# Cross phase: router logits computed expert-major in one PSUM bank, copied to SBUF and turned back to token rows, with the semaphore counts and weight load that go with it

A Trainium2 kernel in raw Bass, reviewed for correctness before it was run.

## The reference

~~~python
import jax, jax.numpy as jnp
from jax import lax
import numpy as np
D_MODEL = 1024
BATCH = 1
SEQ = 512
DEPTH = 1
MEM_LEN = 256
ATT_HEADS = 16
ATT_KV_HEADS = 4
ATT_HEAD_DIM = 64
WINDOW = 128
HG_HEADS = 8
HG_DK = 128
HG_DV = D_MODEL // HG_HEADS
HG_CHUNK = 64
X_HEADS = 4
X_HEAD_DIM = D_MODEL // X_HEADS
N_GROUPS = 4
EXPERTS_PER_GROUP = 8
N_EXPERTS = N_GROUPS * EXPERTS_PER_GROUP
TOP_K = 2
EXPERT_FF = 512
EPS = 1e-6
NEG_BIG = -1e30
F_FLOOR = 1e-30
ATT_Q = ATT_HEADS * ATT_HEAD_DIM
ATT_KV = ATT_KV_HEADS * ATT_HEAD_DIM
HG_K = HG_HEADS * HG_DK
HG_V = HG_HEADS * HG_DV
IN_WIDTHS = (ATT_Q, ATT_KV, ATT_KV, HG_K, HG_K, HG_V, HG_V, D_MODEL, D_MODEL)
P_IN = ATT_Q + 2 * ATT_KV + 2 * HG_K + 2 * HG_V + 2 * D_MODEL
kernel_name = "hybrid_swa_sink_hgrn2_gated_merge_hier_moe"
def rms_norm(x, g):
    xf = x.astype(jnp.float32)
    y = xf * lax.rsqrt(jnp.mean(xf * xf, axis=-1, keepdims=True) + EPS)
    return (y * g.astype(jnp.float32)).astype(x.dtype)
def sliding_window_attention(q, k, v, sinks):
    B, S = q.shape[0], q.shape[1]
    nb = S // WINDOW
    G = ATT_HEADS // ATT_KV_HEADS
    f32 = jnp.float32
    qb = q.reshape(B, nb, WINDOW, ATT_KV_HEADS, G, ATT_HEAD_DIM).astype(f32)
    kb = k.reshape(B, nb, WINDOW, ATT_KV_HEADS, ATT_HEAD_DIM).astype(f32)
    vb = v.reshape(B, nb, WINDOW, ATT_KV_HEADS, ATT_HEAD_DIM).astype(f32)
    def with_prev(t):
        prev = jnp.pad(t[:, :-1], ((0, 0), (1, 0), (0, 0), (0, 0), (0, 0)))
        return jnp.concatenate([prev, t], axis=2)
    kk, vv = with_prev(kb), with_prev(vb)
    s = jnp.einsum('bnqhgd,bnshd->bnhgqs', qb, kk) * (ATT_HEAD_DIM ** -0.5)
    qi = jnp.arange(WINDOW)[:, None]
    kj = jnp.arange(2 * WINDOW)[None, :]
    dist = qi + WINDOW - kj
    blk = jnp.arange(nb)[:, None, None]
    valid = (dist >= 0) & (dist < WINDOW) & ((blk > 0) | (kj >= WINDOW))
    s = jnp.where(valid[None, :, None, None], s, NEG_BIG)
    sink = sinks.astype(f32).reshape(ATT_KV_HEADS, G)[None, None, :, :, None, None]
    m = jnp.maximum(jnp.max(s, axis=-1, keepdims=True), sink)
    p = jnp.where(valid[None, :, None, None], jnp.exp(s - m), 0.0)
    denom = jnp.sum(p, axis=-1, keepdims=True) + jnp.exp(sink - m)
    o = jnp.einsum('bnhgqs,bnshd->bnqhgd', p / denom, vv)
    return o.reshape(B, S, ATT_Q)
def hgrn2_chunkwise(q, k, logf, v):
    B, S = q.shape[0], q.shape[1]
    nc = S // HG_CHUNK
    def to_chunks(t):
        return t.reshape(B, nc, HG_CHUNK, HG_HEADS, t.shape[-1]).transpose(1, 0, 3, 2, 4)
    causal = jnp.tril(jnp.ones((HG_CHUNK, HG_CHUNK), dtype=bool))
    def step(state, xs):
        qc, kc, gc, vc = xs
        b = jnp.cumsum(gc, axis=2)
        o_inter = jnp.einsum('bhtk,bhkv->bhtv', qc * jnp.exp(b), state)
        diff = b[:, :, :, None, :] - b[:, :, None, :, :]
        decay = jnp.where(causal[:, :, None], jnp.exp(jnp.minimum(diff, 0.0)), 0.0)
        a = jnp.einsum('bhtk,bhtsk,bhsk->bhts', qc, decay, kc)
        o_intra = jnp.einsum('bhts,bhsv->bhtv', a, vc)
        b_last = b[:, :, -1:, :]
        new_state = (jnp.exp(b_last[:, :, 0, :])[..., None] * state
                     + jnp.einsum('bhsk,bhsv->bhkv', kc * jnp.exp(jnp.minimum(b_last - b, 0.0)), vc))
        return new_state, o_inter + o_intra
    s0 = jnp.zeros((B, HG_HEADS, HG_DK, HG_DV), jnp.float32)
    _, o = lax.scan(step, s0, (to_chunks(q), to_chunks(k), to_chunks(logf), to_chunks(v)))
    return o.transpose(1, 0, 3, 2, 4).reshape(B, S, HG_HEADS, HG_DV)
def cross_attention(h, memn, w_q, w_kv, w_o):
    B, S = h.shape[0], h.shape[1]
    q = (h @ w_q).reshape(B, S, X_HEADS, X_HEAD_DIM)
    k, v = jnp.split(memn @ w_kv, 2, axis=-1)
    k = k.reshape(B, -1, X_HEADS, X_HEAD_DIM)
    v = v.reshape(B, -1, X_HEADS, X_HEAD_DIM)
    s = jnp.einsum('bqhd,bmhd->bhqm', q, k).astype(jnp.float32) * (X_HEAD_DIM ** -0.5)
    p = jax.nn.softmax(s, axis=-1)
    o = jnp.einsum('bhqm,bmhd->bqhd', p, v.astype(jnp.float32)).reshape(B, S, D_MODEL)
    return o.astype(h.dtype) @ w_o
def hierarchical_moe(h, w_router, b_router, w_gate_up, w_down):
    B, S, D = h.shape
    t = h.reshape(B * S, D)
    logits = (t @ w_router + b_router).astype(jnp.float32)
    g_prob = jax.nn.softmax(logits[:, :N_GROUPS], axis=-1)
    e_logits = logits[:, N_GROUPS:].reshape(-1, N_GROUPS, EXPERTS_PER_GROUP)
    g_top, g_idx = lax.top_k(g_prob, 1)
    e_in = jnp.take_along_axis(e_logits, g_idx[:, :, None], axis=1)[:, 0]
    e_top, e_idx = lax.top_k(e_in, TOP_K)
    e_w = jax.nn.softmax(e_top, axis=-1) * g_top
    eid = g_idx * EXPERTS_PER_GROUP + e_idx
    combine = jnp.sum(jax.nn.one_hot(eid, N_EXPERTS, dtype=jnp.float32) * e_w[..., None], axis=1)
    out = jnp.zeros((B * S, D), jnp.float32)
    for e in range(N_EXPERTS):
        gate, up = jnp.split(t @ w_gate_up[e], 2, axis=-1)
        y = (jax.nn.silu(gate) * up) @ w_down[e]
        out = out + combine[:, e:e + 1] * y.astype(jnp.float32)
    return out.astype(h.dtype).reshape(B, S, D)
def setup_inputs(seed: int = 0) -> dict:
    key = jax.random.key(seed)
    ks = jax.random.split(key, 20)
    n = jax.random.normal
    D = D_MODEL
    return {
        "x": n(ks[0], (BATCH, SEQ, D), jnp.float32),
        "mem": n(ks[1], (BATCH, MEM_LEN, D), jnp.float32),
        "mix_norm": 1.0 + 0.05 * n(ks[2], (DEPTH, D), jnp.float32),
        "w_in": n(ks[3], (DEPTH, D, P_IN), jnp.float32) * D ** -0.5,
        "b_in": 0.02 * n(ks[4], (DEPTH, P_IN), jnp.float32),
        "attn_sinks": 0.5 * n(ks[5], (DEPTH, ATT_HEADS), jnp.float32),
        "hg_lb_logits": 0.5 * n(ks[6], (DEPTH, HG_K), jnp.float32),
        "hg_out_norm": 1.0 + 0.05 * n(ks[7], (DEPTH, HG_DV), jnp.float32),
        "w_out": n(ks[8], (DEPTH, D, D), jnp.float32) * D ** -0.5,
        "cross_norm": 1.0 + 0.05 * n(ks[9], (DEPTH, D), jnp.float32),
        "mem_norm": 1.0 + 0.05 * n(ks[10], (D,), jnp.float32),
        "w_cq": n(ks[11], (DEPTH, D, D), jnp.float32) * D ** -0.5,
        "w_ckv": n(ks[12], (DEPTH, D, 2 * D), jnp.float32) * D ** -0.5,
        "w_co": n(ks[13], (DEPTH, D, D), jnp.float32) * D ** -0.5,
        "ffn_norm": 1.0 + 0.05 * n(ks[14], (DEPTH, D), jnp.float32),
        "w_router": n(ks[15], (DEPTH, D, N_GROUPS + N_EXPERTS), jnp.float32) * D ** -0.5,
        "b_router": 0.01 * n(ks[16], (DEPTH, N_GROUPS + N_EXPERTS), jnp.float32),
        "w_gate_up": n(ks[17], (DEPTH, N_EXPERTS, D, 2 * EXPERT_FF), jnp.float32) * D ** -0.5,
        "w_down": n(ks[18], (DEPTH, N_EXPERTS, EXPERT_FF, D), jnp.float32) * EXPERT_FF ** -0.5,
        "final_norm": 1.0 + 0.05 * n(ks[19], (D,), jnp.float32),
    }
def reference(x, mem, mix_norm, w_in, b_in, attn_sinks, hg_lb_logits, hg_out_norm, w_out,
              cross_norm, mem_norm, w_cq, w_ckv, w_co, ffn_norm, w_router, b_router,
              w_gate_up, w_down, final_norm):
    B, S = x.shape[0], x.shape[1]
    f32 = jnp.float32
    offs = [sum(IN_WIDTHS[:i + 1]) for i in range(len(IN_WIDTHS) - 1)]
    lb_soft = jax.nn.softmax(hg_lb_logits.astype(f32), axis=0)
    lb_all = jnp.cumsum(lb_soft, axis=0) - lb_soft[0]
    memn = rms_norm(mem, mem_norm)
    for l in range(DEPTH):
        h = rms_norm(x, mix_norm[l])
        proj = h @ w_in[l] + b_in[l]
        q_a, k_a, v_a, q_h, f_h, i_h, og_h, g_a, g_h = jnp.split(proj, offs, axis=-1)
        att = sliding_window_attention(
            q_a.reshape(B, S, ATT_HEADS, ATT_HEAD_DIM),
            k_a.reshape(B, S, ATT_KV_HEADS, ATT_HEAD_DIM),
            v_a.reshape(B, S, ATT_KV_HEADS, ATT_HEAD_DIM),
            attn_sinks[l])
        lb = lb_all[l].reshape(HG_HEADS, HG_DK)
        fpre = f_h.astype(f32).reshape(B, S, HG_HEADS, HG_DK)
        f_gate = lb + (1.0 - lb) * jax.nn.sigmoid(fpre)
        logf = jnp.log(jnp.maximum(f_gate, F_FLOOR))
        k_h = (1.0 - lb) * jax.nn.sigmoid(-fpre)
        qh = jax.nn.silu(q_h.astype(f32)).reshape(B, S, HG_HEADS, HG_DK)
        vh = i_h.astype(f32).reshape(B, S, HG_HEADS, HG_DV)
        o_h = hgrn2_chunkwise(qh, k_h, logf, vh)
        hg = rms_norm(o_h, hg_out_norm[l]).reshape(B, S, HG_V) * jax.nn.silu(og_h.astype(f32))
        mix = (jax.nn.sigmoid(g_a.astype(f32)) * att + jax.nn.sigmoid(g_h.astype(f32)) * hg).astype(x.dtype)
        x = x + mix @ w_out[l]
        x = x + cross_attention(rms_norm(x, cross_norm[l]), memn, w_cq[l], w_ckv[l], w_co[l])
        x = x + hierarchical_moe(rms_norm(x, ffn_norm[l]), w_router[l], b_router[l], w_gate_up[l], w_down[l])
    return rms_norm(x, final_norm)
_drawn_inputs = setup_inputs
def setup_inputs(seed=0):
    import zlib
    import numpy as np
    out = dict(_drawn_inputs(seed))
    spreads = {}
    factors = {'attn_sinks': 8.0,
     'cross_norm': 3.005,
     'mem_norm': 2.872,
     'ffn_norm': 2.717,
     'b_router': 6.891}
    for name, (base, spread) in spreads.items():
        noise = np.random.default_rng([zlib.crc32(name.encode()), seed]).standard_normal(out[name].shape)
        drawn = base * np.exp(spread * noise) if base else spread * noise
        out[name] = __import__('jax').numpy.asarray(drawn.astype(out[name].dtype))
    for name, factor in factors.items():
        out[name] = (out[name] * factor).astype(out[name].dtype)
    return out
~~~

## The kernel before

This version passed the check below.

Parts that the change does not touch are left out, as marked.

~~~python
import numpy as np
import concourse.bass as bass
from concourse import mybir
from concourse.alu_op_type import AluOpType as ALU
from contextlib import ExitStack
F32 = mybir.dt.float32
BF16 = mybir.dt.bfloat16
I32 = mybir.dt.int32
U32 = mybir.dt.uint32
ACT = mybir.ActivationFunctionType
AX = mybir.AxisListType
P = 128
SEQ, D, MEM = 512, 1024, 256
NT, MT, KC = SEQ // P, MEM // P, D // P
HEADS, KVH, HD = 16, 4, 64
NJ = 8
XH, XD = 4, 256
NG, EPG, NE, FF = 4, 8, 32, 512
EPS, NEG, FLOOR, BIG = 1e-6, -1e30, 1e-30, 1e38
LN_CUT = 2.0 ** -60
ATT_SCALE, X_SCALE = HD ** -0.5, XD ** -0.5
C_QA, C_KA, C_VA, C_QH, C_FH, C_IH, C_OG, C_GA, C_GH = 0, 1024, 1280, 1536, 2560, 3584, 4608, 5632, 6656
LN_EXP_SET = "natural_log_exp_and_others"
SLOTS = 64
NB = 7
WB = 3
LEVELS = 7
FAR_ROW = 2.0 ** 20
LATE = 2
EARLY, REST = 3, 512
SPLITS = NT * D // REST
PAIRS_OF = ((0, 1), (4, 6), (3, 5))
PAIR_AT = (0, 7, 15)
ITEMS = 22
VALUE_AT = 14
HALF_K, HALF_T = KC // 2, SEQ // 2
# ... lines 37 to 58 left out
def build_kernel(nc, x, mem, mix_norm, w_in, b_in, attn_sinks, hg_lb_logits, hg_out_norm, w_out, cross_norm,
                 mem_norm, w_cq, w_ckv, w_co, ffn_norm, w_router, b_router, w_gate_up, w_down, final_norm, out):
    with ExitStack() as whole:
        def sb(name, shape, dt=F32, ctx=whole):
            return ctx.enter_context(nc.sbuf_tensor(name, shape, dt))
        psum = [whole.enter_context(nc.psum_tensor(f"bank{i}", [P, 512], F32)) for i in range(8)]
# ... lines 65 to 89 left out
        weights_landed = {n: [whole.enter_context(nc.semaphore(f"{n}_landed{i}")) for i in range(WB)]
                          for n in ("gate_up_lo", "gate_up_hi", "down")}
        ring_landed = [whole.enter_context(nc.semaphore(f"ring_landed{q}")) for q in range(4)]
        mem_home, k_home = (nc.dram_tensor(n, (P, KC, MEM), F32, kind="Internal").ap() for n in ("mem_home", "k_home"))
        x_home = nc.dram_tensor("x_home", (P, NT, D), F32, kind="Internal").ap()
        x_away = whole.enter_context(nc.semaphore("x_away"))
        y_dram = nc.dram_tensor("expert_out", ((NE - LATE) * SLOTS, D), F32, kind="Internal").ap()
        x_kept = nc.dram_tensor("x_kept", (P, KC, SEQ), F32, kind="Internal").ap()
# ... lines 98 to 110 left out
        win_landed = [front_scope.enter_context(nc.semaphore(f"win_landed{i}")) for i in range(NB)]
# ... lines 112 to 130 left out
def setup_phase(nc, psum, v):
    g = v
    with ExitStack() as ctx:
        def sb(name, shape, dt=F32):
            return ctx.enter_context(nc.sbuf_tensor(name, shape, dt))
        def sem(name):
            return ctx.enter_context(nc.semaphore(name))
# ... lines 138 to 172 left out
        BLOCKS = KC + 4
        MEM_BANKS = (4, 5, 2, 3)
        @block.sync
        def _(sp):
# ... lines 177 to 186 left out
            sp.wait_ge(x_got, KC)
            sp.dma_start(g["x_kept"], x_t[:]).then_inc(x_spilled, 16)
            sp.wait_ge(mem_got, KC)
            sp.dma_start(g["mem_home"], mem_t[:]).then_inc(x_spilled, 16)
            cols = (C_FH, C_QH, C_IH, C_QA, C_OG, C_GA, C_GH)
            for q in (0, 1, 4, 6, 2, 3, 5):
                c = cols[q]
                sp.dma_start(g["slot_at"][q], columns(g["w_in"], 0, c)).then_inc(g["win_landed"][q], 16)
            sp.wait_ge(evac, KC)
            sp.dma_start(g["k_home"], k_mem).then_inc(x_spilled, 16)
            sp.wait_ge(x_spilled, 48)
        @block.scalar
        def _(act):
# ... lines 200 to 204 left out
            act.wait_ge(const, 8)
            def root(rows, n, cols, before):
                for t in range(n):
                    if before + t:
# ... lines 209 to 222 left out
            for k in range(KC):
                act.wait_ge(tr_x, k + 1)
                act.activation(x_t[:, k], psum[4 + k % 2][:], ACT.Copy).then_inc(x_got, 1)
        @block.gpsimd
        def _(pool):
# ... lines 228 to 270 left out
        def _(pe):
            def weights_in(n):
                pe.wait_ge(g["ring_landed"][n % 4], 16 * (n // 4 + 1))
                if n >= 4:
                    pe.wait_ge(evac, n - 3)
            def memory_keys(n):
                weights_in(n)
# ... lines 278 to 295 left out
            pe.wait_ge(rows_landed, 16 * len(row_loads))
            pe.transpose(psum[7][:, 0:101], small_rows[:], ident[0:101, 0:101]).then_inc(cols_tr, 1)
            memory_keys(0)
            spread_rstd(MT, 1)
# ... lines 300 to 324 left out
        def _(dve):
# ... lines 326 to 358 left out
            def keys_out(n):
                dve.wait_ge(mm_done, n + 1)
                dve.tensor_tensor(k_mem[:, n, :], psum[n % 4][:, 0:MEM], mem_rstd[:], ALU.mult).then_inc(evac, 1)
            keys_out(0)
            keys_out(1)
# ... lines 364 to 371 left out
            for q in range(2):
                n = KC + q
                dve.wait_ge(mm_done, n + 1)
                for u in range(2):
                    src = slice(u * HD, (u + 1) * HD)
                    for half in range(2):
                        last = dve.tensor_scalar(g["k_dup"][half * HD:(half + 1) * HD, 2 * q + u], psum[n % 4][src, :],
                                                 b[src, C_KA // P + q:C_KA // P + q + 1], None, ALU.add)
                last.then_inc(evac, 1)
            for q in range(2):
                n = KC + 2 + q
                dve.wait_ge(mm_done, n + 1)
                c = q * P
                dve.tensor_tensor(g["v_kv"][:, :, c:c + P], psum[n % 4][:].rearrange("p (t f) -> p t f", f=P),
                                  v_bias[:, c:c + P].unsqueeze(1).broadcast_to([P, NT, P]), ALU.add).then_inc(evac, 1)
def mixer_phase(nc, psum, g):
    ident, eps = g["ident"], g["eps"]
    with ExitStack() as ctx:
        def sb(name, shape, dt=F32, c=ctx):
            return c.enter_context(nc.sbuf_tensor(name, shape, dt))
        mix = g["mix"]
        with ExitStack() as inner:
            def t2(name, shape=(P, SEQ)):
                return [sb(f"{name}{i}", list(shape), c=inner) for i in range(2)]
            def sem(name):
                return inner.enter_context(nc.semaphore(name))
# ... lines 398 to 452 left out
            PROJ, MIX, BANKS_READ, Q_READ = 9, 22, 21, 15
# ... lines 454 to 472 left out
            def _(sp):
                win = g["w_in"][0].rearrange("(k p) f -> p k f", p=P)
                FREED = {0: 7, 1: None, 4: 14, 6: None, 2: 15, 5: 22, 3: None}
# ... lines 476 to 745 left out
            def _(act):
# ... lines 747 to 851 left out
                def memory_rows(n):
                    act.wait_ge(items, ITEMS * NJ + ITEMS + n + 1)
                    act.wait_ge(proj_done, NJ)
                    for t in range(MT):
                        rows = act.activation(g["v_mem"][:, t, n * P:(n + 1) * P], psum[n % 2][:, t * P:(t + 1) * P], ACT.Copy,
                                              scale=g["mem_r"][:, t:t + 1])
                    rows.then_inc(taken, 1)
                def decay(i, m, src):
                    act.wait_ge(dif, 8 * m + i + 1)
# ... lines 861 to 908 left out
            def _(dve):
# ... lines 910 to 1028 left out
                def piece(q, m, mp, k):
                    order.wait()
                    if q == 0:
                        dve.wait_ge(qk, m + 1)
                        dve.wait_ge(diag, m + 1)
                        for u in range(2):
                            own = slice(u * 64, (u + 1) * 64)
                            last = dve.tensor_tensor(aa[own, :, own], MX0[own, 0:NT * 64].rearrange("p (c t) -> p c t", t=64),
                                                     ident[own, own].unsqueeze(1).broadcast_to([64, NT, 64]), ALU.mult)
                        last.then_inc(ke_r, 1)
                        for i, (u, n) in enumerate(units):
# ... lines 1040 to 1094 left out
def cross_phase(nc, psum, g):
    ident, eps, mix = g["ident"], g["eps"], g["mix"]
    R = g["routing"]
    NR = NG + NE
    with ExitStack() as ctx:
        def sb(name, shape, dt=F32):
            return ctx.enter_context(nc.sbuf_tensor(name, shape, dt))
        def sem(name):
            return ctx.enter_context(nc.semaphore(name))
        def over(tile, width):
            return tile[:].rearrange("p k f -> p (k f)").rearrange("p (k t) -> p k t", t=width)
        x_t = sb("x_t", [P, KC, SEQ])
        h_rows, k_mem, v_mem, ring, x_rows = g["h_rows"], g["k_mem"], g["v_mem"], g["ring"], g["x_rows"]
        W1, W2 = g["weights"][1], g["weights"][2]
        W0 = g["weights"][0]
        hg, q_x, o_x = over(W1[0], SEQ), over(W1[1], SEQ), over(W2[2], SEQ)
        t_sums = [over(tile, HALF_T).rearrange("p (i k) t -> p i k t", i=4) for tile in (W0[0], W0[1], W1[0])]
        spare = over(W0[2], P)
        w_sums = [[spare[:, 12 * i + HALF_K * n:12 * i + HALF_K * (n + 1)] for n in range(3)] for i in range(2)]
        sq = o_x
        sc = [over(W2[0], MEM)[:, NT * i:NT * (i + 1)] for i in range(2)]
        pt = [over(W2[0], SEQ)[:, 2 * MT + MT * i:2 * MT + MT * (i + 1)] for i in range(2)]
        ln, r = sb("ln_c", [P, SEQ]), sb("r_c", [P, SEQ])
        mx, rs, den = (sb(n, [P, XH, NT]) for n in ("mx_c", "rs_c", "den_c"))
        w_r = sb("w_r", [P, KC, NR])
        gf_row = sb("gf_row", [P, D])
        squares, squares_v = r[:, 0:P], r[:, P:2 * P]
        ss = sb("ss_c", [P, NT, KC])
        mean_s, ln_s, r_s, a_s = (sb(n, [P, NT]) for n in ("mean_s", "ln_s", "r_s", "a_s"))
        ln_x, r_x, a_x, scale_x = (sb(n, [P, NT]) for n in ("ln_x", "r_x", "a_x", "scale_x"))
        PAIRS = KC // 2
        DENSE_ITEMS = 2 + 7 * (PAIRS - 1)
        TURNED = [0, 1] + [k for p in range(1, PAIRS) for k in (2 * p + 1, 2 * p)]
        def first_item(pair):
            return DENSE_ITEMS * (pair // PAIRS) + (2 + 7 * (pair % PAIRS - 1) if pair % PAIRS else 0)
        def items_of(pair):
            return first_item(pair + 1)
        def split_no(pair):
            return pair // PAIRS * (PAIRS - 1) + pair % PAIRS - 1
        landed = g["ring_landed"]
        mm_done, evac = sem("c_block_mm"), sem("c_block_read")
        hg_set, squared, sq_summed, mean_mm, rooted = (
            sem(n) for n in ("x_scaled", "x_squared", "squares_summed", "mean_mm", "rooted_c"))
        w_r_landed, x_back, gf_landed, w_r_set = sem("w_r_landed"), sem("x_back"), sem("gf_landed"), sem("w_r_scaled")
        scores, maxed, exped, normed, turned, rows, outs, taken = (
            sem(n) for n in ("x_scores", "x_max", "x_exp", "x_probs", "x_turned", "x_rows_s", "x_out", "x_taken"))
        x_steps = sem("x_steps")
        t_summed, w_summed = sem("token_sums"), sem("weight_sums")
        logits_mm, rt, r_exp, counts, back, back_got, back_got_v = (
            sem(n) for n in ("logits", "route_steps", "route_exp", "places", "turned_back", "x_rows_taken", "h_rows_taken"))
        sq_rows, root_s, scaled = sem("rows_squared"), sem("root_s"), sem("h_rows_scaled")
        consts = sem("route_consts")
        lg = ln[:, NT * NE:NT * NE + NT * NR].rearrange("p (t f) -> p t f", f=NR)
        gp, geq = sb("gp", [P, NT, NG]), sb("geq", [P, NT, NG])
        g1, m1, m2, t1 = (sb(n, [P, NT]) for n in ("g1", "m1", "m2", "t1"))
        e_in, eq, oh1, oh2 = (sb(n, [P, NT, EPG]) for n in ("e_in", "eq", "oh1", "oh2"))
        prod = r[:, 2 * P:3 * P].rearrange("p (t g e) -> p t g e", g=NG, e=EPG)
        sel1, sel2 = R["sel1"][:], R["sel2"][:]
        both = ln[:, 0:NT * NE].rearrange("p (t e) -> p t e", e=NE)
        rev = sb("rev", [P, EPG])
        ROUTE_EXP, ROUTE_CHOSEN = (3, 21), 24
        LOGITS = (psum[2], psum[3], psum[6], psum[7])
        block = ctx.enter_context(nc.Block())
        @block.sync
        def _(sp):
            def weights(pair):
                sp.wait_ge(mm_done, items_of(pair - 2))
                for n in (2 * pair, 2 * pair + 1):
                    src = columns((g["w_out"], g["w_cq"], g["w_co"])[n // KC], n % KC)
                    sp.dma_start(ring[:, n % 4], src).then_inc(landed[n % 4], 16)
            for pair in range(2, 6):
                weights(pair)
            load_chunk(sp, g, 0, 0, "gate_up_lo")
            for pair in range(6, 8):
                weights(pair)
            load_chunk(sp, g, 1, 1, "down")
            for pair in range(8, 10):
                weights(pair)
            load_chunk(sp, g, 0, 0, "gate_up_hi")
            sp.wait_ge(scores, XH)
            load_chunk(sp, g, 1, 1, "gate_up_hi")
            for pair in range(10, 12):
                weights(pair)
            load_chunk(sp, g, 2, 2, "gate_up_lo")
            sp.wait_ge(mm_done, items_of(3 * PAIRS - 1))
            load_chunk(sp, g, 1, 1, "gate_up_lo")
            sp.wait_ge(back_got, KC)
            sp.dma_start(g["x_home"], x_rows[:]).then_inc(g["x_away"], 16)
            load_chunk(sp, g, 0, 0, "down")
            load_chunk(sp, g, 2, 2, "gate_up_hi")
            load_chunk(sp, g, 2, 2, "down")
        @block.gpsimd
        def _(pool):
            pool.iota(rev[:], [[-1, EPG]], base=EPG, channel_multiplier=0,
                      allow_small_or_imprecise_dtypes=True).then_inc(consts, 1)
            def sums_of(pair):
                a, b = ring[:, 2 * pair % 4], ring[:, (2 * pair + 1) % 4]
                n = split_no(pair)
                s_1, s_2, s_4 = w_sums[pair % 2]
                low, high = slice(0, HALF_K), slice(HALF_K, KC)
                if pair >= 2:
                    pool.wait_ge(mm_done, items_of(pair - 2))
                for block in (2 * pair, 2 * pair + 1):
                    pool.wait_ge(landed[block % 4], 16 * (3 + block // 4 + 1))
                pool.tensor_tensor(s_1, b[:, low], b[:, high], ALU.add).then_inc(w_summed, 1)
                pool.wait_ge(w_summed, 4 * n + 1)
                pool.tensor_tensor(s_2, s_1, a[:, low], ALU.subtract).then_inc(w_summed, 1)
                pool.tensor_tensor(b[:, low], a[:, low], b[:, low], ALU.subtract).then_inc(w_summed, 1)
                pool.wait_ge(w_summed, 4 * n + 2)
                pool.tensor_tensor(s_4, a[:, high], s_2, ALU.subtract).then_inc(w_summed, 1)
            def add_squares(i):
                pool.wait_ge(squared, i + 1)
                if i > 1:
                    pool.wait_ge(sq_summed, i - 1)
                pool.tensor_tensor(sq[:, 0], sq[:, 0], sq[:, TURNED[i]], ALU.add).then_inc(sq_summed, 1)
            sums_of(1)
            add_squares(1)
# ... lines 1212 to 1217 left out
            for dense in range(1, 3):
                for pair in range(PAIRS * dense + 1, PAIRS * dense + PAIRS):
                    sums_of(pair)
        @block.tensor
        def _(pe):
            def block_in(n):
                pe.wait_ge(landed[n % 4], 16 * (3 + n // 4 + 1))
            def bank_of(item):
                if item >= 2:
                    pe.wait_ge(evac, item - 1)
                return psum[item % 2]
            def whole_ks(block, act, ks, first, last, order=range(KC), ready=None):
# ... lines 1230 to 1240 left out
            def product(pair, act, i):
                n = split_no(pair)
                dense = pair // PAIRS
                a, b = ring[:, 2 * pair % 4], ring[:, (2 * pair + 1) % 4]
                s_1, s_2, s_4 = w_sums[pair % 2]
                t_1, t_3, t_2, t_4 = (t_sums[dense][:, u] for u in range(4))
                quarter = token_quarters(act)
                high = slice(HALF_K, KC)
                w, h, w_set, t_set, fresh = ((a, quarter[0][0], 0, 0, True), (a[:, high], quarter[1][0], 0, 0, True),
                                             (s_2, t_2, 2, 3, False), (b, t_3, 3, 2, True), (s_1, t_1, 1, 1, False),
# ... lines 1251 to 1266 left out
            def head_scores(h):
                pe.wait_ge(evac, items_of(PAIRS + h))
                if h >= 1:
                    pe.wait_ge(exped, NT * h)
# ... lines 1271 to 1276 left out
            def turn_probs(h):
                pe.wait_ge(normed, h + 1)
                for m in range(MT):
                    if h:
                        pe.wait_ge(rows, MT * h - MT + m + 1)
                    for t in range(NT):
                        mm = pe.transpose(psum[4 + m][:, t * P:(t + 1) * P], sc[h % 2][:, t, m * P:(m + 1) * P],
                                          ident[:])
                    mm.then_inc(turned, 1)
            def values(h):
                pe.wait_ge(rows, MT * (h + 1))
                for c in range(2):
                    if h:
                        pe.wait_ge(taken, 2 * h - 2 + c + 1)
                    else:
                        pe.wait_ge(rooted, 1)
                    for m in range(MT):
                        mm = pe.matmul(psum[6 + c][:], v_mem[:, m, (2 * h + c) * P:(2 * h + c + 1) * P],
                                       pt[h % 2][:, m], start=(m == 0), stop=(m == MT - 1))
                    mm.then_inc(outs, 1)
            def route_rows(i):
                n = TURNED[i]
                pe.wait_ge(evac, items_of(2 * PAIRS + n // 2) - (1 if n >= 2 and n % 2 else 0))
                if i == 0:
                    pe.wait_ge(exped, NT * XH)
                    pe.wait_ge(taken, 2 * XH)
                    pe.wait_ge(w_r_set, 1)
                    pe.wait_ge(rows, MT * XH)
                if i >= 2:
                    pe.wait_ge(back_got, i - 1)
                for t in range(NT):
                    mm = pe.transpose(psum[4 + i % 2][:, t * P:(t + 1) * P], x_t[:, n, t * P:(t + 1) * P], ident[:])
                mm.then_inc(back, 1)
                for t in range(NT):
                    mm = pe.matmul(LOGITS[t][:, 0:NR], x_t[:, n, t * P:(t + 1) * P], w_r[:, n], start=(i == 0),
                                   stop=(i == KC - 1))
                mm.then_inc(logits_mm, 1)
            whole(0, mix)
            whole(1, mix)
            for pair in range(1, PAIRS):
                products(pair, mix, 0, 7)
            whole(KC, hg, TURNED, hg_set)
            pe.wait_ge(sq_summed, KC - 1)
            for t in range(NT):
                mm = pe.matmul(psum[6][:, t:t + 1], sq[:, 0, t * P:(t + 1) * P], g["mean_d"][:, 0:1], start=True, stop=True)
            mm.then_inc(mean_mm, 1)
            whole(KC + 1, hg)
            q = PAIRS + 1
            products(q, hg, 0, 3)
            head_scores(0)
            products(q, hg, 3, 7)
            turn_probs(0)
            products(q + 1, hg, 0, 4)
            values(0)
            head_scores(1)
            products(q + 1, hg, 4, 7)
            products(q + 2, hg, 0, 1)
# ... lines 1334 to 1342 left out
            first, second = 2 * KC, 2 * KC + 1
            out = 2 * PAIRS
            block_in(first)
            bank_of(first_item(out))
            pe.wait_ge(taken, 4)
            whole_ks(first, o_x, sooner, 0, KC - 1)
            pe.wait_ge(taken, 6)
            whole_ks(first, o_x, early, 0, KC - 1)
            turn_probs(3)
            block_in(second)
            bank_of(first_item(out) + 1)
            whole_ks(second, o_x, sooner, 0, KC - 1)
            values(3)
            whole_ks(second, o_x, early, 0, KC - 1)
            pe.wait_ge(taken, 8)
            whole_ks(first, o_x, late, 0, KC - 1).then_inc(mm_done, 1)
            whole_ks(second, o_x, late, 0, KC - 1).then_inc(mm_done, 1)
            for pair in range(out + 1, out + PAIRS):
                done = 2 * (pair - out - 1)
                products(pair, o_x, 0, 2)
                route_rows(done)
                products(pair, o_x, 2, 5)
                route_rows(done + 1)
                products(pair, o_x, 5, 7)
            route_rows(KC - 2)
            route_rows(KC - 1)
            def keep_warm(n):
                for _ in range(n):
                    pe.matmul(psum[1][:], ident[:], x_t[:, 0], start=True, stop=True)
            keep_warm(9)
            pe.wait_ge(rt, ROUTE_CHOSEN)
            pe.matmul(psum[0][:, 0:NE], g["tri"][:], both[:, 0], start=True, stop=True)
            pe.matmul(psum[0][:, NE:NT * NE], g["tri"][:], both[:, 1:NT], start=True, stop=False)
            for u in range(NT - 1, 0, -1):
                mm = pe.matmul(psum[0][:, u * NE:NT * NE], g["ones"][:], both[:, 0:NT - u], start=False, stop=(u == 1))
            mm.then_inc(counts, 1)
            for u in range(NT):
                mm = pe.matmul(psum[2][:, 0:NE], g["ones"][:], both[:, u], start=(u == 0), stop=(u == NT - 1))
            mm.then_inc(counts, 1)
        @block.scalar
        def _(act):
            act.preload_act_table_set(LN_EXP_SET)
            act.dma_start(x_t[:], g["x_kept"]).then_inc(x_back, 16)
            act.dma_start(w_r[:], g["w_router"][0].rearrange("(k p) f -> p k f", p=P)).then_inc(w_r_landed, 16)
            act.dma_start(gf_row[:], g["ffn_norm"][0].partition_broadcast(P)).then_inc(gf_landed, 16)
            for i, k in enumerate(TURNED):
                act.wait_ge(evac, k + 1 if k < 2 else first_item(k // 2) + (6 if k % 2 else 7))
                act.activation(hg[:, k], x_t[:, k], ACT.Copy, scale=g["g_cross"][:, k:k + 1]).then_inc(hg_set, 1)
                act.activation(sq[:, k], x_t[:, k], ACT.Square).then_inc(squared, 1)
            act.wait_ge(mean_mm, 1)
            act.activation(ln_x[:], psum[6][:, 0:NT], ACT.Ln, bias=eps[:, 0:1]).then_inc(squared, 1)
# ... lines 1394 to 1396 left out
            for h in range(XH):
# ... lines 1398 to 1404 left out
                def rows_of(h):
                    for m in range(MT):
                        act.wait_ge(turned, MT * h + m + 1)
                        if h >= 2:
                            act.wait_ge(outs, 2 * (h - 1))
                        act.activation(pt[h % 2][:, m], psum[4 + m][:], ACT.Copy).then_inc(rows, 1)
                rows_of(h)
            squared_here = 0
            for i, n in enumerate(TURNED):
                act.wait_ge(back, i + 1)
                here = x_rows[:, :, n * P:(n + 1) * P]
# ... lines 1416 to 1425 left out
            act.wait_ge(root_s, 2)
            act.activation(r_s[:], ln_s[:], ACT.Exp, scale=-0.5).then_inc(root_s, 1)
            act.wait_ge(rt, 1)
            act.wait_ge(back_got_v, KC)
            for t in range(NT):
                act.activation(h_rows[:, t], h_rows[:, t], ACT.Copy, scale=r_s[:, t:t + 1]).then_inc(scaled, 1)
            act.wait_ge(rt, ROUTE_EXP[0])
            act.activation(gp[:], gp[:], ACT.Exp).then_inc(r_exp, 1)
# ... lines 1434 to 1436 left out
        def _(dve):
            def whole_out(block, k, dst, add):
                item = first_item(block // 2) + block % 2
                dve.wait_ge(mm_done, item + 1)
                if add:
                    dve.tensor_tensor(dst[:, k], dst[:, k], psum[item % 2][:], ALU.add).then_inc(evac, 1)
                else:
                    dve.tensor_copy(dst[:, k], psum[item % 2][:]).then_inc(evac, 1)
            def products_out(pair, dst, add, first=0, last=7):
                k = 2 * pair % KC
                low, high = slice(0, HALF_T), slice(HALF_T, SEQ)
                for i in range(first, last):
                    block, half, again = ((0, low, None), (0, low, 0), (1, low, None), (1, high, None), (1, high, 3),
# ... lines 1450 to 1453 left out
                    if again is not None:
                        dve.wait_ge(evac, first_item(pair) + again + 1)
                    if add or again is not None:
                        dve.tensor_tensor(here, here, bank, ALU.add).then_inc(evac, 1)
                    else:
                        dve.tensor_copy(here, bank).then_inc(evac, 1)
            def token_sums(dense, act, ks, last=True):
                quarter = token_quarters(act)
# ... lines 1462 to 1492 left out
            def head_out(h):
                for c in range(2):
                    dve.wait_ge(outs, 2 * h + c + 1)
                    dve.tensor_copy(o_x[:, 2 * h + c], psum[6 + c][:]).then_inc(taken, 1)
            low_sum(0, mix)
            token_sums(0, mix, slice(0, HALF_K))
            dve.wait_ge(x_back, 16)
            for n in range(2):
                whole_out(n, n, x_t, True)
            for pair in range(1, PAIRS):
                products_out(pair, x_t, True)
            dve.wait_ge(hg_set, HALF_K)
            low_sum(1, hg)
            dve.wait_ge(hg_set, KC)
            token_sums(1, hg, slice(0, HALF_K))
            dve.wait_ge(w_r_landed, 16)
            dve.tensor_tensor(w_r[:], w_r[:], g["g_ffn"].unsqueeze(2).broadcast_to([P, KC, NR]), ALU.mult).then_inc(w_r_set, 1)
            whole_out(KC, 0, q_x, False)
            dve.wait_ge(squared, KC + 2)
# ... lines 1512 to 1514 left out
            whole_out(KC + 1, 1, q_x, False)
            q = PAIRS + 1
            products_out(q, q_x, False, 0, 3)
            maxes(0)
# ... lines 1519 to 1536 left out
            dve.wait_ge(taken, 6)
            low_sum(2, o_x)
            token_sums(2, o_x, slice(0, HALF_K // 2), last=False)
            head_out(3)
            dve.wait_ge(taken, 2 * XH)
            token_sums(2, o_x, slice(HALF_K // 2, HALF_K))
            dve.wait_ge(gf_landed, 16)
            def rows_scaled(i):
                n = TURNED[i]
                dve.wait_ge(back_got, i + 1)
                c = slice(n * P, (n + 1) * P)
                dve.tensor_tensor(h_rows[:, :, c], x_rows[:, :, c],
                                  gf_row[:, c].unsqueeze(1).broadcast_to([P, NT, P]), ALU.mult).then_inc(back_got_v, 1)
            out = 2 * PAIRS
            for n in range(2):
                whole_out(2 * KC + n, n, x_t, True)
            for pair in range(out + 1, out + PAIRS):
                done = 2 * (pair - out - 1)
                products_out(pair, x_t, True, 0, 3)
                rows_scaled(done)
                products_out(pair, x_t, True, 3, 6)
                rows_scaled(done + 1)
                products_out(pair, x_t, True, 6, 7)
            for i in range(KC - 2, KC):
                n = TURNED[i]
                dve.wait_ge(back_got, i + 1)
                for t in range(2, NT):
                    here = x_rows[:, t, n * P:(n + 1) * P]
                    st.link(dve.tensor_tensor_reduce(squares_v, here, here, 1.0 / D, 0.0, ALU.mult, ALU.add,
                                                     ss[:, t, n:n + 1]))
            dve.wait_ge(sq_rows, NT * KC - 4)
            dve.tensor_reduce(mean_s[:], ss[:], AX.X, ALU.add).then_inc(root_s, 1)
            rows_scaled(KC - 2)
            rows_scaled(KC - 1)
            dve.wait_ge(root_s, 3)
            newton(dve, st, r_s[:], a_s[:], mean_s[:], eps[:, 0:1])
            k = Steps(dve, rt)
            dve.wait_ge(logits_mm, KC)
            dve.wait_ge(consts, 1)
            for t in range(NT):
                last = dve.scalar_tensor_tensor(lg[:, t], LOGITS[t][:, 0:NR], r_s[:, t:t + 1], g["router_b"][:],
                                                ALU.mult, ALU.add)
            k.link(last)
            gl = lg[:, :, 0:NG]
            def bc(t, n):
                return t[:].unsqueeze(2).broadcast_to([P, NT, n])
            k.link(dve.tensor_reduce(g1[:], gl, AX.X, ALU.max))
            k.did(dve.tensor_tensor(gp[:], gl, bc(g1, NG), ALU.subtract))
            assert k.n == ROUTE_EXP[0]
            def first_max(one, values, top, n):
                k.link(dve.tensor_tensor(one, values, bc(top, n), ALU.is_equal))
                k.link(dve.tensor_tensor(one, one, rev[:, 0:n].unsqueeze(1).broadcast_to([P, NT, n]), ALU.mult))
                k.link(dve.tensor_reduce(t1[:], one, AX.X, ALU.max))
                k.link(dve.tensor_tensor(one, one, bc(t1, n), ALU.is_equal))
            first_max(geq[:], gl, g1, NG)
            grp = geq[:].unsqueeze(3).broadcast_to([P, NT, NG, EPG])
            k.link(dve.tensor_tensor(prod, lg[:, :, NG:].rearrange("p t (g e) -> p t g e", e=EPG), grp, ALU.mult))
            k.link(dve.tensor_reduce(e_in[:], prod.rearrange("p t g e -> p t e g"), AX.X, ALU.add))
            k.link(dve.tensor_reduce(m1[:], e_in[:], AX.X, ALU.max))
            first_max(oh1[:], e_in[:], m1, EPG)
            k.link(dve.scalar_tensor_tensor(eq[:], oh1[:], NEG, e_in[:], ALU.mult, ALU.add))
            k.link(dve.tensor_reduce(m2[:], eq[:], AX.X, ALU.max))
# ... lines 1599 to 1625 left out
CHUNKS = {"gate_up_lo": ("w_gate_up", 0, 0), "gate_up_hi": ("w_gate_up", 1, 1), "down": ("w_down", None, 2)}
# ... lines 1627 to 1641 left out
def expert_phase(nc, psum, g):
    ident, h_rows = g["ident"], g["h_rows"]
    R = g["routing"]
    y_dram = g["y_dram"]
    y_over = nc.dram_tensor("over_out", (NE * (SEQ - SLOTS), D), F32, kind="Internal").ap()
    FC = FF // P
    with ExitStack() as ctx:
        def sb(name, shape, dt=F32, c=ctx):
            return c.enter_context(nc.sbuf_tensor(name, shape, dt))
        def sem(name, c=ctx):
            return c.enter_context(nc.semaphore(name))
# ... lines 1653 to 1730 left out
        with ExitStack() as inner:
# ... lines 1732 to 1746 left out
            G, R_, U, Y, T = psum[0], psum[1], (psum[2], psum[3]), (psum[4], psum[5]), (psum[6], psum[7])
            PAIRS = NE // 2
# ... lines 1749 to 1751 left out
            FIRST, EACH, LOOPS = 8, 6, 3
# ... lines 1753 to 1776 left out
            def tensor_main(pe):
# ... lines 1778 to 1809 left out
                def turn(e, q, w, i, j):
# ... lines 1811 to 1829 left out
                    if isinstance(e, int) and e == 2:
                        pe.wait_ge(maxrow, 1)
                        pe.transpose(T[1][0:1, 0:P], longest_f[:], ident[:]).then_inc(maxrow_got, 1)
                over_experts(pe, turn)
                longest = over["longest"](pe)
# ... lines 1835 to 1837 left out
            def scalar_main(act):
# ... lines 1839 to 1847 left out
                def rows_out(e, q, i):
                    act.wait_ge(dn_mm, e + 1)
                    if isinstance(e, int) and e >= NE - LATE:
                        act.wait_ge(stored[1], 16 * (PAIRS - 1))
                        for n in range(2):
                            rows = slice((q ^ n) * SLOTS, (q ^ n) * SLOTS + SLOTS)
                            act.activation(late_yy[n][rows, :], Y[q][rows, :], ACT.Copy).then_inc(y_got if n else late_got, 1)
                        return
                    after(act, stored[q], 16 * i)
# ... lines 1857 to 1890 left out
                for q in range(2):
                    act.wait_ge(stored[q], 16 * (PAIRS - 1))
                longest = over["longest"](act)
                hidden_rows(NE - 1, 1)
                rows_out(NE - 1, 1, PAIRS - 1)
                return longest
            TABLE = 37
# ... lines 1898 to 2030 left out
def overflow_pass(nc, psum, g, v, ctx):
    R = g["routing"]
# ... lines 2033 to 2038 left out
    FC = FF // P
    PASSES = SEQ // SLOTS - 1
# ... lines 2041 to 2043 left out
    used = ctx.enter_context(nc.semaphore("over_steps"))
    LOADS = len(range(0, NE, WB))
    G, R_, U, Y, T = psum[0], psum[1], psum[2], psum[4], psum[6]
# ... lines 2047 to 2115 left out
def finish_phase(nc, psum, g, v, ctx):
    x_rows, eps, R = g["h_rows"], g["eps"], g["routing"]
    y_dram, y_stored = v["y_dram"], v["stored"]
    def sb(name, shape, dt=F32):
        return ctx.enter_context(nc.sbuf_tensor(name, shape, dt))
    def sem(name):
        return ctx.enter_context(nc.semaphore(name))
# ... lines 2123 to 2130 left out
    EARLY_ROWS = NE - LATE
    def sum_banks(t):
        return [psum[2 * t + n] for n in range(2)]
    def gpsimd_last(pool):
        def rows_of(table, rows):
            for t in range(NT):
                for y, row in zip((y1, y2), rows):
# ... lines 2138 to 2154 left out
    def sync_last(sp):
        for t in range(NT):
            sp.wait_ge(done, t + 1)
            sp.dma_start(g["out"][0].rearrange("(n p) d -> n p d", p=P)[t], y2[:, t]).then_inc(stored, 16)
        sp.wait_ge(stored, 16 * NT)
    def tensor_last(pe):
# ... lines 2161 to 2163 left out
        def own_rows(t):
            pe.wait_ge(summed, t + 1)
            for n, bank in enumerate(sum_banks(t)):
                pe.matmul(bank[:], g["ident"][:], x_rows[:, t, n * 512:(n + 1) * 512], start=False, stop=True).then_inc(pe_summed, 1)
        pe.wait_ge(v["late_got"], 2 + LATE)
        pe.wait_ge(v["y_got"], NE)
# ... lines 2170 to 2182 left out
    def vector_last(dve):
        k = Steps(dve, v["table_steps"], 1, v["TABLE"] + 1 + NT)
        dve.wait_ge(g_landed, 16)
        for t in range(NT):
# ... lines 2187 to 2189 left out
            for n, bank in enumerate(sum_banks(t)):
                half = slice(n * 512, (n + 1) * 512)
                last = dve.scalar_tensor_tensor(y2[:, t, half], bank[:], rf[:, c], final_g[:, half], ALU.mult, ALU.mult)
            last.then_inc(done, 1)
    def scalar_last(act):
        act.wait_ge(v["dn_mm"], EARLY_ROWS)
# ... lines 2196 to 2209 left out
_INS = ["x", "mem", "mix_norm", "w_in", "b_in", "attn_sinks", "hg_lb_logits", "hg_out_norm", "w_out", "cross_norm",
        "mem_norm", "w_cq", "w_ckv", "w_co", "ffn_norm", "w_router", "b_router", "w_gate_up", "w_down", "final_norm"]
def kernel(**inputs):
# ... lines 2213 to 2216 left out
    for name in _INS:
        a = np.ascontiguousarray(inputs[name])
        arrays[f"in_{name}"] = a
        args.append(nc.dram_tensor(f"in_{name}", a.shape, mybir.dt.from_np(a.dtype), kind="ExternalInput").ap())
    out = nc.dram_tensor("out", (1, SEQ, D), F32, kind="ExternalOutput").ap()
# ... lines 2222 to 2225 left out
~~~

## The change

The router product is reorganised so that the small router weight block is stationary and 512 tokens stream past it, in place of four narrow matmuls per row block. The two blocks of a pair go to separate partition halves of one bank. The vector engine copies both partial sums into a free slice of `o_x`. The tensor engine then adds them and turns them back to token rows with identity matmuls, and the last weight load of that buffer waits for this to finish.

~~~diff
--- before.py
+++ after.py
@@ -1152,9 +1152,9 @@
         sel1, sel2 = R["sel1"][:], R["sel2"][:]
         both = ln[:, 0:NT * NE].rearrange("p (t e) -> p t e", e=NE)
         rev = sb("rev", [P, EPG])
         ROUTE_EXP, ROUTE_CHOSEN = (3, 21), 24
-        LOGITS = (psum[2], psum[3], psum[6], psum[7])
+        turned_lg = o_x[:, 0]
         block = ctx.enter_context(nc.Block())
         @block.sync
         def _(sp):
             def weights(pair):
@@ -1181,8 +1181,9 @@
             sp.wait_ge(back_got, KC)
             sp.dma_start(g["x_home"], x_rows[:]).then_inc(g["x_away"], 16)
             load_chunk(sp, g, 0, 0, "down")
             load_chunk(sp, g, 2, 2, "gate_up_hi")
+            sp.wait_ge(logits_mm, PAIRS + 1)
             load_chunk(sp, g, 2, 2, "down")
         @block.gpsimd
         def _(pool):
             pool.iota(rev[:], [[-1, EPG]], base=EPG, channel_multiplier=0,
@@ -1306,11 +1307,21 @@
                     pe.wait_ge(back_got, i - 1)
                 for t in range(NT):
                     mm = pe.transpose(psum[4 + i % 2][:, t * P:(t + 1) * P], x_t[:, n, t * P:(t + 1) * P], ident[:])
                 mm.then_inc(back, 1)
+            def logits_of(pair):
+                for u in range(2):
+                    n = TURNED[2 * pair + u]
+                    mm = pe.matmul(psum[2][64 * u:64 * u + NR, :], w_r[:, n], x_t[:, n], start=(pair == 0),
+                                   stop=(pair == PAIRS - 1))
+                mm.then_inc(logits_mm, 1)
+            def logit_rows():
+                pe.wait_ge(evac, items_of(3 * PAIRS - 1) + 2)
                 for t in range(NT):
-                    mm = pe.matmul(LOGITS[t][:, 0:NR], x_t[:, n, t * P:(t + 1) * P], w_r[:, n], start=(i == 0),
-                                   stop=(i == KC - 1))
+                    for u in range(2):
+                        rows = slice(64 * u, 64 * u + NR)
+                        mm = pe.matmul(psum[3][:, t * NR:(t + 1) * NR], turned_lg[rows, t * P:(t + 1) * P],
+                                       ident[rows, rows], start=(u == 0), stop=(u == 1))
                 mm.then_inc(logits_mm, 1)
             whole(0, mix)
             whole(1, mix)
             for pair in range(1, PAIRS):
@@ -1362,15 +1373,19 @@
                 products(pair, o_x, 0, 2)
                 route_rows(done)
                 products(pair, o_x, 2, 5)
                 route_rows(done + 1)
+                logits_of(done // 2)
                 products(pair, o_x, 5, 7)
             route_rows(KC - 2)
             route_rows(KC - 1)
+            logits_of(PAIRS - 1)
             def keep_warm(n):
                 for _ in range(n):
                     pe.matmul(psum[1][:], ident[:], x_t[:, 0], start=True, stop=True)
-            keep_warm(9)
+            keep_warm(2)
+            logit_rows()
+            keep_warm(7)
             pe.wait_ge(rt, ROUTE_CHOSEN)
             pe.matmul(psum[0][:, 0:NE], g["tri"][:], both[:, 0], start=True, stop=True)
             pe.matmul(psum[0][:, NE:NT * NE], g["tri"][:], both[:, 1:NT], start=True, stop=False)
             for u in range(NT - 1, 0, -1):
@@ -1558,8 +1573,13 @@
                 rows_scaled(done + 1)
                 products_out(pair, x_t, True, 6, 7)
             for i in range(KC - 2, KC):
                 n = TURNED[i]
+                if i == KC - 1:
+                    dve.wait_ge(logits_mm, PAIRS)
+                    for u in range(2):
+                        rows = slice(64 * u, 64 * u + NR)
+                        dve.tensor_copy(turned_lg[rows], psum[2][rows, :]).then_inc(evac, 1)
                 dve.wait_ge(back_got, i + 1)
                 for t in range(2, NT):
                     here = x_rows[:, t, n * P:(n + 1) * P]
                     st.link(dve.tensor_tensor_reduce(squares_v, here, here, 1.0 / D, 0.0, ALU.mult, ALU.add,
@@ -1570,12 +1590,12 @@
             rows_scaled(KC - 1)
             dve.wait_ge(root_s, 3)
             newton(dve, st, r_s[:], a_s[:], mean_s[:], eps[:, 0:1])
             k = Steps(dve, rt)
-            dve.wait_ge(logits_mm, KC)
+            dve.wait_ge(logits_mm, PAIRS + 1)
             dve.wait_ge(consts, 1)
             for t in range(NT):
-                last = dve.scalar_tensor_tensor(lg[:, t], LOGITS[t][:, 0:NR], r_s[:, t:t + 1], g["router_b"][:],
+                last = dve.scalar_tensor_tensor(lg[:, t], psum[3][:, t * NR:(t + 1) * NR], r_s[:, t:t + 1], g["router_b"][:],
                                                 ALU.mult, ALU.add)
             k.link(last)
             gl = lg[:, :, 0:NG]
             def bc(t, n):
~~~

## The check

The check is the build for the chip, then a run in the instruction-level simulator with its race detector on. The run must end, and the outputs must be finite and agree with the reference within bounds. The ways it can end:

A. it passes
B. a data race: two accesses to the same memory (SBUF, PSUM or DRAM) that nothing orders, a PSUM bank conflict among them
C. a semaphore race: a wait that different increments can meet, or an increment or clear that is not ordered with a wait and can change what the wait sees
D. deadlock or hang: instructions wait on each other for ever, whether the build finds the cycle, the simulator stops, or the run times out
E. NaN or inf turns up in an output or on the way
F. wrong values: finite, but they differ from the reference by more than the check allows
G. a read of memory that was never written or still holds another tile's data, or an access out of bounds
H. the build refuses the kernel: no space, an operand or instruction that the hardware rules do not allow, or a check of the builder such as low-precision accumulation
I. the chip stops the program with an error

## The review, before the run

**PSUM bank 2 (partial logits).** `logits_of` writes `psum[2][64 * u:64 * u + NR, :]`, which is partitions 0–35 and 64–99.
- Both groups are open in one bank at once, each with `start=(pair == 0)`. The Trainium skill's PSUM page says a starting matmul clears the bank only over the 32-partition quadrants it writes. M=36 rounds up to 64, so u=0 clears 0–63 and u=1 clears 64–127. Neither wipes the other.
- Earlier users of the bank are drained in `route_rows(0)` by `exped, NT * XH`, ahead of `logits_of(0)`. `w_r_set` is waited for there too.
- The later `counts` matmul into `psum[2]` follows PE's wait for evac 71, so the DVE copy has finished reading.

**Inputs.** `logits_of(p)` follows `route_rows(2p)` and `route_rows(2p+1)`. Those waits cover both columns: evac 48 for pair 0, 54 then 55 for pair 1, and 68 then 69 for pair 3. The calls are `done // 2` = 0, 1, 2 and then `PAIRS - 1`, so each block is used once.

**Semaphore `logits_mm`.** Four increments come from `logits_of` and one from `logit_rows`, all on PE. DVE waits for 4 and then 5, and SP waits for 5. The old wait for `KC` = 8 is replaced.

**Semaphore `evac`.** `items_of(11)` is 3 × 23 = 69. The two new copies make 71, and `logit_rows` waits for exactly 69 + 2. All the increments shown come from DVE in program order, and no visible wait breaks when the count runs higher.

**`turned_lg = o_x[:, 0]`.** PE's last reads of `o_x` are the final `products(pair, o_x, 5, 7)`, issued before `logits_of(3)`. DVE writes only after `logits_mm` reaches 4. The earlier uses as `sq` and in `token_sums` are ordered through PE's dense products. The buffer is `W2[2]`, which the last DMA overwrites. `sp.wait_ge(logits_mm, PAIRS + 1)` puts that DMA behind PE's last read, and behind the DVE copies through evac 71.

**Deadlock.** DVE waits for 4 before its last square reduction. PE reaches 4 needing only evac 69 and `back_got` 6, both available by then. `logit_rows` needs only the two copies. SP's late wait holds up no consumer in this block.

**Bank 3.** Each t has its own 36 columns, 144 in all. A new `start` clears bits but keeps data, and the previous t's group is already closed. DVE reads after 5, and PE then writes only banks 1, 0 and 2.

**Shapes and unwritten bytes.** K=36 at partitions 0 or 64 matches `ident[rows, rows]`, which is a true 36×36 identity. Rows 36–63 and 100–127 are never read. Starts at 0 and 64 are legal, and the kernel already slices operands at partition 64.

**Numerics.** Only the fp32 summation order changes: two partial sums, added by an identity product. A flipped routing choice would need a near tie.

**Least trusted place.** In `logit_rows`, adjacent u=0 and u=1 matmuls use different row tiles (0–63 and 64–127) and accumulate into the same columns of `psum[3]` with no wait between them. The PSUM page reports that such writes can collide on silicon. The simulator should treat them as ordered instructions of one engine, but a stricter bank checker would object here. A smaller doubt is whether left-out code still waits for the old `logits_mm` count or names `LOGITS`.

Chances: A 84, B 6, C 1, D 2, E 1, F 3, G 1, H 2, I 0.

Forecast: A

## The result

The version failed with a data race.

~~~text
PsumBankConflict: PSUM bank conflict (core 0): PE WRITE(bank3) and the earlier PE WRITE(bank3) both use PSUM bank 3, partitions 0-31, and nothing orders them: the earlier instruction is PE instruction #2570 and engine PE is only synchronized with PE instructions through #2567. PSUM collision: two Tensor Engine matmuls from different row tiles (stationary operands at SBUF partitions 0 and 64, tiling mode 64x128) write the same PSUM bank quadrant (partitions 0-127 and 0-127) without ordering. The PE array runs different row tiles of one tiling mode concurrently; on trn2 this is NRT error 1004 (PSUM_COLLISION) at 4 or more fp32 columns per matmul and silently wrong sums at 1-2 columns. Order the two with a semaphore wait, or put them on different banks. (neuron-cc's scheduler fences such pairs, in a pass concourse does not run; Tile serializes the accesses to each PSUM bank.)
Prior Instruction I-6888 :  PE Matmult wait:S[c_block_read]>=71 out=[dt.float32@bank3_set:[[512, 128], [1, 36]]] in=[dt.float32@ident_set:[[128, 36], [1, 36]], dt.float32@weights_2down_set:[[4096, 36], [1, 128]]] start_tensor_calc=True stop_tensor_calc=False tile_size=(64, 128) tile_position=(0, 0) 
Current Instruction I-6889 :  PE Matmult out=[dt.float32@bank3_set:[[512, 128], [1, 36]]] in=[dt.float32@ident_set+8256:[[128, 36], [1, 36]], dt.float32@weights_2down_set+262144:[[4096, 36], [1, 128]]] start_tensor_calc=False stop_tensor_calc=True tile_size=(64, 128) tile_position=(64, 0) 
~~~

## The repair

A later version passed the same check. Against the failing version:

~~~diff
--- before.py
+++ after.py
@@ -1147,18 +1147,19 @@
         lg = ln[:, NT * NE:NT * NE + NT * NR].rearrange("p (t f) -> p t f", f=NR)
         gp, geq = sb("gp", [P, NT, NG]), sb("geq", [P, NT, NG])
         g1, m1, m2, t1 = (sb(n, [P, NT]) for n in ("g1", "m1", "m2", "t1"))
         e_in, eq, oh1, oh2 = (sb(n, [P, NT, EPG]) for n in ("e_in", "eq", "oh1", "oh2"))
         prod = r[:, 2 * P:3 * P].rearrange("p (t g e) -> p t g e", g=NG, e=EPG)
         sel1, sel2 = R["sel1"][:], R["sel2"][:]
         both = ln[:, 0:NT * NE].rearrange("p (t e) -> p t e", e=NE)
         rev = sb("rev", [P, EPG])
         ROUTE_EXP, ROUTE_CHOSEN = (3, 21), 24
+        halves = ln[:, NT * NE + NT * NR:NT * NE + (NT + 1) * NR]
         turned_lg = o_x[:, 0]
         block = ctx.enter_context(nc.Block())
         @block.sync
         def _(sp):
             def weights(pair):
                 sp.wait_ge(mm_done, items_of(pair - 2))
                 for n in (2 * pair, 2 * pair + 1):
                     src = columns((g["w_out"], g["w_cq"], g["w_co"])[n // KC], n % KC)
                     sp.dma_start(ring[:, n % 4], src).then_inc(landed[n % 4], 16)
@@ -1311,22 +1312,20 @@
             def logits_of(pair):
                 for u in range(2):
                     n = TURNED[2 * pair + u]
                     mm = pe.matmul(psum[2][64 * u:64 * u + NR, :], w_r[:, n], x_t[:, n], start=(pair == 0),
                                    stop=(pair == PAIRS - 1))
                 mm.then_inc(logits_mm, 1)
             def logit_rows():
                 pe.wait_ge(evac, items_of(3 * PAIRS - 1) + 2)
                 for t in range(NT):
-                    for u in range(2):
-                        rows = slice(64 * u, 64 * u + NR)
-                        mm = pe.matmul(psum[3][:, t * NR:(t + 1) * NR], turned_lg[rows, t * P:(t + 1) * P],
-                                       ident[rows, rows], start=(u == 0), stop=(u == 1))
+                    mm = pe.matmul(psum[3][:, t * NR:(t + 1) * NR], turned_lg[:, t * P:(t + 1) * P], halves,
+                                   start=True, stop=True)
                 mm.then_inc(logits_mm, 1)
             whole(0, mix)
             whole(1, mix)
             for pair in range(1, PAIRS):
                 products(pair, mix, 0, 7)
             whole(KC, hg, TURNED, hg_set)
             pe.wait_ge(sq_summed, KC - 1)
             for t in range(NT):
                 mm = pe.matmul(psum[6][:, t:t + 1], sq[:, 0, t * P:(t + 1) * P], g["mean_d"][:, 0:1], start=True, stop=True)
@@ -1503,18 +1502,19 @@
             def probs(h):
                 dve.wait_ge(exped, NT * (h + 1))
                 st.link(dve.reciprocal(den[:, h], rs[:, h]))
                 dve.tensor_tensor(sc[h % 2], sc[h % 2], den[:, h].unsqueeze(2).broadcast_to([P, NT, MEM]),
                                   ALU.mult).then_inc(normed, 1)
             def head_out(h):
                 for c in range(2):
                     dve.wait_ge(outs, 2 * h + c + 1)
                     dve.tensor_copy(o_x[:, 2 * h + c], psum[6 + c][:]).then_inc(taken, 1)
+            dve.tensor_tensor(halves, ident[:, 0:NR], ident[:, 64:64 + NR], ALU.add)
             low_sum(0, mix)
             token_sums(0, mix, slice(0, HALF_K))
             dve.wait_ge(x_back, 16)
             for n in range(2):
                 whole_out(n, n, x_t, True)
             for pair in range(1, PAIRS):
                 products_out(pair, x_t, True)
             dve.wait_ge(hg_set, HALF_K)
             low_sum(1, hg)
~~~

## Which parts matter

Each of these was run through the same check:

- only the part of the repair at lines 1156 to 1156 (from `turned_lg = o_x[:, 0]`) of the failing version: failed with a data race, as before
- the repair without its part at lines 1320 to 1323 (from `for u in range(2):`) of the failing version: failed with a data race, as before
- the repair without its part at lines 1512 to 1512 (from `low_sum(0, mix)`) of the failing version: read memory that it had not written, or went out of bounds ("RuntimeError: Attempt to read data for sbuf tensor ln_c (id: 101) accessed memory that's potentially conflicting with /   - tmp (line 391, ")

## Why

The fault is the inner loop of `logit_rows`. For each `t` it issues two matmuls into the same place, `psum[3][:, t * NR:(t + 1) * NR]`. The first takes its stationary operand from `rows = slice(64 * u, 64 * u + NR)` with u=0, which is SBUF partitions 0–35. The second takes it from partitions 64–99 with u=1.

A contraction over 36 rows starting at partition 0 or 64 does not use the whole array. The tool prints `tile_size=(64, 128) tile_position=(0, 0)` for the first and `tile_position=(64, 0)` for the second. These are two row tiles of one tiling mode, and the PE array runs such tiles concurrently. Both write all 128 partitions of bank 3, at the same 36 columns, and no wait stands between them. Program order on one engine does not count as ordering here. The Trainium skill, "PSUM — Partial Sum Buffer", says that different row tiles may not access one bank at the same time and that software must keep them apart.

The two reported instructions are the pair of the first trip, t=0. Both outputs start at column 0 of bank 3. The earlier one has `start_tensor_calc=True` and carries the wait `S[c_block_read]>=71`, which is `pe.wait_ge(evac, items_of(3 * PAIRS - 1) + 2)`. The later one has `start_tensor_calc=False` and no wait.

The instruction numbers agree, if each matmul counts as one instruction and waits ride on the instruction after them. The evac wait proves that DVE's two copies are done, and those copies waited for `logits_mm` at `PAIRS`. PE is therefore known to be finished through the last matmul of `logits_of(PAIRS - 1)`, which would be #2567. `keep_warm(2)` adds #2568 and #2569, and t=0, u=0 is #2570. Nothing later is known to be complete when u=1 is issued.

The repair replaces the u loop with one matmul per `t`. It contracts all 128 partitions of `turned_lg` against `halves`, with `start=True, stop=True`. `halves` is `ident[:, 0:NR]` plus `ident[:, 64:64 + NR]`, so column c holds a one at rows c and 64 + c and zero elsewhere. The two partial sums are now added inside the array by one instruction with one row tile. This is a cure, since the conflicting pair no longer exists.

Rows 36–63 and 100–127 of `turned_lg` are now read, but `halves` is zero there. The passing run shows that what lies in them did no harm.

The run of parts decides which lines matter:
- With everything but the loop change, the race stays. That change removes the fault.
- The `halves` view alone changes nothing, because it is only a name for columns 272–307 of `ln`.
- Without the DVE instruction that fills `halves`, the race report gives way to a conflicting read of `ln_c`, whose bytes were last another tensor's. That line supplies the new operand and has no part in the race itself.

PE reads `halves` only after evac reaches 71. DVE makes those increments long after the fill in its own stream.

The two open groups of `logits_of` in bank 2, the new waits on `logits_mm`, SP's wait before the last weight load and the reuse of `o_x[:, 0]` are the same in the passing version. They have nothing to do with the failure. The tool's text suggests a wait between the two, or different banks, which here would need a later add. The u=0 matmul of the next trip meets the previous u=1 in the same bank too, so a wait inside each trip alone would leave that pair unordered. Neither way was run.

## On a chip

It would probably do harm on a chip. The Trainium skill, "PSUM — Partial Sum Buffer", reports that two TensorE writes from different row tiles of one tiling mode into one bank and quadrant raise `PSUM_COLLISION` (status 1004) from 4 fp32 columns per matmul, and each matmul here writes 36. No chip run of this kernel is shown.

## The review in hindsight

The review found the right lines and the right mechanism, then set them aside and forecast A with B at 6. The wrong step is "The simulator should treat them as ordered instructions of one engine". That assumed the race detector orders PE against itself by program order, and nothing had been checked to support it. Letter B of the check names a PSUM bank conflict outright, and the passage the review relied on gives a threshold it did not apply: 4 columns against `NR` = 36.

It also wrote that such writes "can collide on silicon", as if a remote chance. The code shows every condition: operands at partitions 0 and 64, a contraction of 36, the same `psum[3]` columns on all partitions, and back-to-back issue with no wait.

"K=36 at partitions 0 or 64 matches `ident[rows, rows]`" and "Starts at 0 and 64 are legal" were true of shape and legality. The same slices also select two concurrent row tiles, which the review itself named under its least trusted place.

The bank 2 argument was right. There the contraction is over all 128 partitions and the outputs lie on disjoint partitions.

## What to carry to other kernels

When matmuls contract over fewer than 128 partitions, write down the start partition of each stationary operand. Two in one tiling mode that start at different row-tile positions may run at once, so they must not write one PSUM bank and quadrant without a wait or an explicit drain, even as start and stop of one accumulation group. Splitting by output partition is a different case: column tiles may share a bank on disjoint partitions, but check that accumulation groups open at once also lie in different 32-partition quadrants. To add two partial sums held on different partitions, contract over all 128 rows once, with a stacked identity that is zero on the unused rows. Check that the unused rows of the data operand hold written, finite values, because zero times NaN or infinity is NaN.
